# A change to a kernel

A Trainium2 kernel in Tile for eight cores. Each change is traced through the code before it is run; then its result is given, and at the end why.

## The inputs

From the reference program:

~~~python
D_MODEL = 1024
BATCH = 1
SEQ = 256
DEPTH = 2
HEAD_DIM = 64
Q_BLOCK = 128
MLA_HEADS = 4
MLA_Q_RANK = 256
MLA_KV_RANK = 128
MLA_NOPE = 64
MLA_ROPE = 32
MLA_QK = MLA_NOPE + MLA_ROPE
MLA_V = 64
ROPE_THETA = 10000.0
SWA_Q_HEADS = 8
SWA_KV_HEADS = 2
SWA_WINDOW = 128
SB_HEADS = 4
WIDTH_A = MLA_HEADS * MLA_V
WIDTH_B = SWA_Q_HEADS * HEAD_DIM
WIDTH_C = SB_HEADS * HEAD_DIM
MIX_WIDTH = WIDTH_A + WIDTH_B + WIDTH_C
COLS_A = MLA_Q_RANK + MLA_KV_RANK + MLA_ROPE
COLS_B = (SWA_Q_HEADS + 2 * SWA_KV_HEADS) * HEAD_DIM
COLS_C = 3 * SB_HEADS * HEAD_DIM
IN_COLS = COLS_A + COLS_B + COLS_C
D_FF = 2816
N_EXPERTS = 8
TOP_K = 2
D_FF_EXPERT = 3584
MOE_BLOCK = 256
N_DENSE = (DEPTH + 1) // 2
N_MOE = DEPTH // 2
RMS_EPS = 1e-6
NEG = -1e30
kernel_name = "hybrid_mla_swa_stickbreaking_moe"
_drawn_inputs = setup_float32
def setup_float32(seed: int = 0) -> dict:
    keys = jax.random.split(jax.random.key(0), 22)
    def nrm(i, shape, scale):
        return jax.random.normal(keys[i], shape, jnp.float32) * scale
    def gain(i, shape):
        return 1.0 + nrm(i, shape, 0.02)
    L = DEPTH
    return {
        "x": nrm(0, (BATCH, SEQ, D_MODEL), 1.0),
        "attn_norm_g": gain(1, (L, D_MODEL)),
        "w_in": nrm(2, (L, D_MODEL, IN_COLS), D_MODEL ** -0.5),
        "mla_cq_norm_g": gain(3, (L, MLA_Q_RANK)),
        "mla_w_uq": nrm(4, (L, MLA_Q_RANK, MLA_HEADS * MLA_QK), MLA_Q_RANK ** -0.5),
        "mla_ckv_norm_g": gain(5, (L, MLA_KV_RANK)),
        "mla_w_ukv": nrm(6, (L, MLA_KV_RANK, MLA_HEADS * (MLA_NOPE + MLA_V)), MLA_KV_RANK ** -0.5),
        "mla_qn_g": gain(7, (L, MLA_QK)),
        "mla_kn_g": gain(8, (L, MLA_QK)),
        "swa_qn_g": gain(9, (L, HEAD_DIM)),
        "swa_kn_g": gain(10, (L, HEAD_DIM)),
        "swa_sinks": nrm(11, (L, SWA_Q_HEADS), 1.0),
        "out_norm_g": gain(12, (L, MIX_WIDTH)),
        "w_out": nrm(13, (L, MIX_WIDTH, D_MODEL), MIX_WIDTH ** -0.5),
        "ffn_norm_g": gain(14, (L, D_MODEL)),
        "dense_w_gate": nrm(15, (N_DENSE, D_MODEL, D_FF), D_MODEL ** -0.5),
        "dense_w_up": nrm(16, (N_DENSE, D_MODEL, D_FF), D_MODEL ** -0.5),
        "dense_w_down": nrm(17, (N_DENSE, D_FF, D_MODEL), D_FF ** -0.5),
        "router_w": nrm(18, (N_MOE, D_MODEL, N_EXPERTS), D_MODEL ** -0.5),
        "moe_w_gate": nrm(19, (N_MOE, N_EXPERTS, D_MODEL, D_FF_EXPERT), D_MODEL ** -0.5),
        "moe_w_up": nrm(20, (N_MOE, N_EXPERTS, D_MODEL, D_FF_EXPERT), D_MODEL ** -0.5),
        "moe_w_down": nrm(21, (N_MOE, N_EXPERTS, D_FF_EXPERT, D_MODEL), D_FF_EXPERT ** -0.5),
    }
def setup_float32(seed=0):
    import zlib
    import numpy as np
    out = dict(_drawn_inputs(seed))
    spreads = {}
    factors = {'mla_cq_norm_g': 5.825,
     'mla_ckv_norm_g': 3.363,
     'mla_qn_g': 6.924,
     'mla_kn_g': 4.023,
     'swa_qn_g': 3.949,
     'swa_kn_g': 2.982,
     'ffn_norm_g': 2.784}
    for name, (base, spread) in spreads.items():
        noise = np.random.default_rng([zlib.crc32(name.encode()), seed]).standard_normal(out[name].shape)
        drawn = base * np.exp(spread * noise) if base else spread * noise
        out[name] = __import__('jax').numpy.asarray(drawn.astype(out[name].dtype))
    for name, factor in factors.items():
        out[name] = (out[name] * factor).astype(out[name].dtype)
    return out
def setup_inputs():
    return {k: jnp.asarray(v).astype(jnp.bfloat16) for k, v in setup_float32(0).items()}
~~~

## The kernel

This version passes the check below. Parts that the changes do not touch are left out, as marked.

~~~python
import numpy as np
from contextlib import ExitStack
from concourse import mybir
import concourse.bass as bass
F32 = mybir.dt.float32
F16 = mybir.dt.float16
BF = mybir.dt.bfloat16
AF = mybir.ActivationFunctionType
OP = mybir.AluOpType
AX = mybir.AxisListType
GROUP = [list(range(8))]
EPS = 1e-6
CAP = 128
NEG = -float(2 ** 99)
def input_shard_spec():
    e = ("core_a", "core_b", "hbm")
    return {
        "moe_w_gate": (None, e, None, None),
        "moe_w_up": (None, e, None, None),
        "moe_w_down": (None, e, None, None),
        "dense_w_gate": (None, None, e),
        "dense_w_up": (None, None, e),
        "dense_w_down": (None, e, None),
        "w_out": (None, None, e),
    }
def _tables():
    p = np.arange(128)
    t = {}
    C = {}
# ... lines 30 to 33 left out
    for r in range(8):
# ... lines 35 to 57 left out
        for n, a in parts.items():
            C[n] = (off, off + a.shape[1])
            off += a.shape[1]
        arrs.append(np.concatenate([np.ascontiguousarray(b16).view(np.float32)] + [a.astype(np.float32) for a in parts.values()], 1))
    glob = np.zeros((128, 256 + 128 + 128 + 256), np.float16)
    glob[:, 0:128] = np.eye(128)
# ... lines 64 to 68 left out
    glob[:, 512:768] = np.arange(1, 257)[None, :]
    return np.stack(arrs), C, off, glob
def kernel(tc, ins, outs):
    nc = tc.nc
    V, A, G, PE, SP = nc.vector, nc.scalar, nc.gpsimd, nc.tensor, nc.sync
# ... lines 74 to 81 left out
    with tc.sbuf_pool(name="per", bufs=1) as per:
        s_ps = ExitStack()
        psum = s_ps.enter_context(tc.psum_pool(name="psum", bufs=8))
        def table(name):
            tc.keep_in_program_order(A.preload_act_table_set(name))
        table("natural_log_exp_and_others")
        def ps(dt=F32, name="ps"):
            return psum.tile([128, 2048 // (4 if dt == F32 else 2)], dt, tag="ps", name=name)
        GU = [per.tile([128, 8, 512], BF, name=f"gu{i}", tag=f"gu{i}") for i in range(14)]
        s_w1, s_l0, s_l1 = ExitStack(), ExitStack(), ExitStack()
        W1p = s_w1.enter_context(tc.sbuf_pool(name="W1p", bufs=1, side="right"))
        tab = W1p.tile([128, TW], F32, name="tab")
        glb = per.tile([128, 768], F16, name="glb")
        oh8 = per.tile([128, 8], F32, name="oh8")
        id32 = per.tile([128, 128], F32, name="id32")
        id16 = glb[:, 0:128]
        x_own = per.tile([128, 2, 128], F32, name="x_own")
        epsc = per.tile([128, 1], F32, name="epsc")
        V.memset(epsc[:], EPS)
        def c(n, lo=0, hi=None):
            a, z = C[n]
            if n in ("cmask", "smask", "nmask", "swab"):
                return tab[:, 0:576].bitcast(BF)[:, a + lo:(a + hi if hi is not None else z)]
            return tab[:, a + lo:(a + hi if hi is not None else z)]
        prev = []
        def pre(out, in_, depth=4):
            d = SP.dma_start(out=out, in_=in_)
            if len(prev) >= depth:
                tc.add_manual_dep(d.ins, prev[-depth].name, mybir.DependencyInfo(mybir.DependencyClass.Sync, mybir.DependencyReason.DATA), reason="few loads in flight")
            prev.append(d.ins)
        def load_w1(pool, l):
            w1 = pool.tile([128, 8, 800], BF, name=f"w1_{l}", tag=f"BIG{l}")
            wi = ins["w_in"]
            def ld(dst0, n, src):
                f = pre if l else (lambda o, i: SP.dma_start(out=o, in_=i))
                f(w1[:, :, dst0:dst0 + n], wi[l, :, src].rearrange("(k p) c -> p k c", p=128))
# ... lines 118 to 125 left out
        def load_small(eng):
            S = {}
            gl = per.tile([128, 2, 3], BF, name="gl")
            gb = per.tile([128, 2, 320], BF, name="gb")
            snk = per.tile([128, 2], BF, name="snk")
# ... lines 131 to 133 left out
            glf = per.tile([128, 2, 3], F32, name="glf")
# ... lines 135 to 138 left out
            snf = per.tile([128, 2], F32, name="snf")
            G.tensor_scalar(out=snf[:], in0=snk[:], scalar1=-1.0, scalar2=None, op0=OP.mult)
            return glf, gb, snf
        def load_late(eng):
            go = per.tile([128, 2, 8], BF, name="go")
            og = ins["out_norm_g"]
            for l in range(2):
                eng.dma_start(out=go[0:64, l, :], in_=og[l, 256:768].rearrange("(r p) -> p r", p=64))
                eng.dma_start(out=go[64:128, l, 0:4], in_=og[l, 0:256].rearrange("(r p) -> p r", p=64))
                eng.dma_start(out=go[64:128, l, 4:8], in_=og[l, 768:1024].rearrange("(r p) -> p r", p=64))
            gf = per.tile([128, 3, 128], BF, name="gf")
            eng.dma_start(out=gf[:, 0:2, :], in_=ins["ffn_norm_g"][:, bass.ds(pid * 128, 128)].unsqueeze(0).to_broadcast([128, 2, 128]))
            eng.dma_start(out=gf[:, 2, :], in_=ins["attn_norm_g"][1:2, bass.ds(pid * 128, 128)].to_broadcast([128, 128]))
            return go, gf
        def load_uw(pool, l):
            uq = pool.tile([128, 2, 96], BF, name=f"uq_{l}")
            pre(uq[:], ins["mla_w_uq"][l, :, bass.ds(h_ * 96, 96)].rearrange("(k p) c -> p k c", p=128))
            ukv = pool.tile([128, 128], BF, name=f"ukv_{l}")
            pre(ukv[:], ins["mla_w_ukv"][l, :, bass.ds(h_ * 128, 128)])
            return uq, ukv
        def load_wo(pool, l, go, tag):
            wo = pool.tile([128, 8, 128], BF, name=f"wo_{l}", tag=tag)
            pre(wo[0:64, :, :], ins["w_out"][l, 256:768, :].rearrange("(r p) c -> p r c", p=64))
            pre(wo[64:128, 0:4, :], ins["w_out"][l, 0:256, :].rearrange("(r p) c -> p r c", p=64))
            pre(wo[64:128, 4:8, :], ins["w_out"][l, 768:1024, :].rearrange("(r p) c -> p r c", p=64))
            return wo
        def rstd(out, in_, n):
            A.activation(out, in_, AF.Ln, bias=epsc[0:out.shape[0], :], scale=1.0 / n)
            A.activation(out, out, AF.Exp, scale=-0.5)
        def allgather(out, mine, stream=None):
            with tc.collective(replica_groups=GROUP, shared_outs=[out], sems=1) as cc:
                (r,) = cc.sems
                inc = cc.remote_dma_broadcast_einops(out, mine, remote_sem=r, repeat="R p f -> S p R f")
                cc.wait_inc(r, inc, acquire=[out])
        def alltoall(out, mine):
            with tc.collective(replica_groups=GROUP, shared_outs=[out], sems=1) as cc:
                (r,) = cc.sems
                inc = cc.remote_dma_broadcast_einops(out, mine, remote_sem=r, rearrange="R P S F -> S P R F")
                cc.wait_inc(r, inc, acquire=[out])
        def bcast_row(pool, r2, name):
            p = ps(name="psR")
            for blk in range(2):
                PE.matmul(p[:, blk * 128:(blk + 1) * 128], lhsT=r2[:, blk:blk + 1].to_broadcast([128, 128]), rhs=id32[:], start=True, stop=True)
            o = pool.tile([128, 256], F32, name=name, tag="Rb")
            V.tensor_copy(o[:], p[:, 0:256])
            return o
        def ttr(out, in0, in1, op0, op1, accum, scale=1.0, init=0.0):
            V.tensor_tensor_reduce(out=out, in0=in0, in1=in1, scale=scale, scalar=init, op0=op0, op1=op1, accum_out=accum)
        def attention(pool, W, l, H, ss):
            def T(shape, dt, name, tag=None):
                return pool.tile(shape, dt, name=f"{name}_{l}", tag=f"{tag or name}_{l}")
# ... lines 190 to 193 left out
            QD = F32 if l == 0 else F16
# ... lines 195 to 205 left out
            def proj(out, hh, col, n, q, hi_only=False):
                for k in range(8):
                    for i in range(1 if hi_only else nh):
                        PE.matmul(out, lhsT=w1[:, k, col:col + n], rhs=hh[i][:, k, q], start=(k == 0 and i == 0), stop=(k == 7 and (hi_only or i == nh - 1)))
# ... lines 210 to 239 left out
            def tokmajor(blk):
                p = ps(name="psB")
                for k in range(8):
                    for i, h in enumerate(H):
                        n = 288 if i == 0 else 160
                        PE.matmul(p[:, 0:n], lhsT=h[:, k, blk * 128:(blk + 1) * 128], rhs=w1[:, k, 384:384 + n], start=(k == 0 and i == 0), stop=(k == 7 and i == nh - 1))
                psB.append(p)
            tokmajor(0)
            psD = ps(name="psD")
            for t in range(2):
                PE.matmul(psD[:, 0:1], lhsT=sqA[:, t * 128:(t + 1) * 128], rhs=glb[:, 385:386], start=(t == 0), stop=(t == 1))
            for blk in range(2):
                PE.matmul(psD[:, 1 + blk:2 + blk], lhsT=sqA[:, 256 + blk * 128:384 + blk * 128], rhs=glb[:, 256:257], start=True, stop=True)
            psQ = ps(name="psQ")
            CQ = [cqh, cql][:nh]
            CK = [ckh, ckl][:nh]
            for t in range(2):
                for i, q in enumerate(CQ):
                    PE.matmul(psQ[:, 0:96], lhsT=q[:, t, :], rhs=uq[:, t, :], start=(t == 0 and i == 0), stop=(t == 1 and i == nh - 1))
            for blk in range(2):
                for i, q in enumerate(CK):
                    PE.matmul(psQ[:, 128 + blk * 128:256 + blk * 128], lhsT=q[:, blk * 128:(blk + 1) * 128], rhs=ukv[:], start=(i == 0), stop=(i == nh - 1))
            psZ = ps(name="psZ")
            PE.matmul(psZ[:, 0:256], lhsT=kT[:, 256:384], rhs=kT[:, 0:256], start=True, stop=True)
            tokmajor(1)
            w3 = T([128, 3], F32, "w3")
            V.scalar_tensor_tensor(out=w3[:], in0=psD[:, 0:3], scalar=1.0 / 128, in1=re[:, 1, :], op0=OP.mult, op1=OP.add)
            lw = T([128, 3], F32, "lw")
            f3 = T([128, 3], F32, "f3")
            g3 = T([128, 3], F32, "g3")
            A.activation(lw[:], w3[:], AF.Ln)
            A.activation(f3[:], lw[:], AF.Exp, scale=-0.5)
            A.activation(g3[:], lw[:], AF.Exp, scale=0.5)
            az = T([128, 256], F32, "az")
            zs = T([128, 256], F32, "zs")
            A.activation(az[:], psZ[:, 0:256], AF.Abs, scale=rq8[:])
            A.activation(az[:], az[:], AF.Exp, scale=-1.0)
            A.activation(az[:], az[:], AF.Ln, bias=1.0)
            junk = T([128, 128], F32, "junk")
            S3 = T([128, 3], F32, "S3")
            A.activation(junk[:, 0:96], psQ[:, 0:96], AF.Square, accum_out=S3[:, 0:1])
            for blk in range(2):
                kn = psQ[:, 128 + blk * 128:192 + blk * 128]
                A.activation(junk[:, 0:64], kn, AF.Square, accum_out=S3[:, 1 + blk:2 + blk])
            sp2 = T([128, 2], F32, "sp2")
            n4 = T([128, 2, 2], F32, "n4")
            def sums(blk):
                pe = psB[blk][:, 0:32]
                A.activation(junk[:, 0:32], pe, AF.Square, accum_out=sp2[:, blk:blk + 1])
            sums(0)
            sums(1)
            V.tensor_tensor(out=sp2[:], in0=sp2[:], in1=w3[:, 1:3], op=OP.mult)
            rg = T([128, 2], F32, "rg")
            rr = T([128, 2], F32, "rr")
            V.tensor_tensor(out=rr[:], in0=r2, in1=r2, op=OP.mult)
            V.tensor_tensor(out=sp2[:], in0=sp2[:], in1=rr[:], op=OP.mult)
            V.tensor_tensor(out=S3[:, 1:3], in0=S3[:, 1:3], in1=sp2[:], op=OP.add)
            V.scalar_tensor_tensor(out=S3[:], in0=w3[:], scalar=96 * EPS, in1=S3[:], op0=OP.mult, op1=OP.add)
            A.activation(S3[:], S3[:], AF.Ln, scale=1.0 / 96)
            A.activation(S3[:], S3[:], AF.Exp, scale=-0.5)
            V.tensor_tensor(out=rg[:], in0=g3[:, 1:3], in1=r2, op=OP.mult)
            V.scalar_tensor_tensor(out=zs[:], in0=psZ[:, 0:256], scalar=rq8[:], in1=c("nmask"), op0=OP.mult, op1=OP.add)
            V.scalar_tensor_tensor(out=az[:], in0=zs[:], scalar=0.0, in1=az[:], op0=OP.max, op1=OP.add)
            G.tensor_tensor(out=zs[:], in0=zs[:], in1=az[:], op=OP.subtract)
            qr = T([128, 3, 96], QD, "qr")
            V.tensor_tensor(out=rg[:], in0=rg[:], in1=S3[:, 1:3], op=OP.mult)
            for blk in range(2):
                V.scalar_tensor_tensor(out=qr[:, 1 + blk, 64:96], in0=psB[blk][:, 0:32], scalar=rg[:, blk:blk + 1], in1=gb[:, l, 160:192], op0=OP.mult, op1=OP.mult)
            V.scalar_tensor_tensor(out=qr[:, 0, :], in0=psQ[:, 0:96], scalar=S3[:, 0:1], in1=gb[:, l, 0:96], op0=OP.mult, op1=OP.mult)
            rt = T([128, 3, 64], F32, "rt")
            cs = c("cs").rearrange("p (a b) -> p a b", a=3)
# ... lines 311 to 313 left out
            for blk in range(2):
                V.scalar_tensor_tensor(out=qr[:, 1 + blk, 0:64], in0=psQ[:, 128 + blk * 128:192 + blk * 128], scalar=S3[:, 1 + blk:2 + blk], in1=gb[:, l, 96:160], op0=OP.mult, op1=OP.mult)
            V.tensor_tensor(out=qr[:, :, 64:96], in0=rt[:, :, 0:32], in1=rt[:, :, 32:64], op=OP.add)
            pT = ps(QD, name="pT")
            for i in range(3):
                PE.transpose(pT[0:96, i * 128:(i + 1) * 128], qr[:, i, :], idq)
            for blk in range(2):
                for j in range(2):
                    cc_ = psB[blk][:, 32 + j * 64:96 + j * 64]
                    A.activation(junk[:, 64:128], cc_, AF.Square, accum_out=n4[:, blk, j:j + 1])
            V.scalar_tensor_tensor(out=n4[:], in0=n4[:], scalar=1.0 / 64, in1=re[:, 1, 1:3].unsqueeze(2).to_broadcast([128, 2, 2]), op0=OP.mult, op1=OP.add)
            A.activation(n4[:], n4[:], AF.Ln)
            A.activation(n4[:], n4[:], AF.Exp, scale=-0.5)
            qT = T([96, 384], QD, "qT")
            A.activation(qT[:], pT[0:96, 0:384], AF.Copy)
            spm = T([128, 256], F32, "spm")
            V.tensor_tensor(out=spm[:], in0=az[:], in1=c("smask"), op=OP.mult)
            cum = T([128, 256], F32, "cum", "sqA")
            V.tensor_tensor_scan(out=cum[:], data0=glb[:, 256:257].to_broadcast([128, 256]), data1=spm[:], initial=0.0, op0=OP.mult, op1=OP.add)
            nT = T([128, 1], F32, "nT")
            V.tensor_scalar(out=nT[:], in0=cum[:, 255:256], scalar1=-1.0, scalar2=None, op0=OP.mult)
            V.tensor_tensor(out=zs[:], in0=zs[:], in1=cum[:], op=OP.add)
            eZ = T([128, 256], F16, "eZ")
            A.activation(eZ[:], zs[:], AF.Exp, bias=nT[:])
            psS = ps(name="psS")
            PE.matmul(psS[:, 0:256], lhsT=qT[:, 0:128], rhs=qT[:, 128:384], start=True, stop=True)
            wq = T([128, 4, 64], QD, "wq")
            for blk in range(2):
                for j in range(2):
                    V.scalar_tensor_tensor(out=wq[:, blk * 2 + j, :], in0=psB[blk][:, 32 + j * 64:96 + j * 64], scalar=n4[:, blk, j:j + 1], in1=gb[:, l, 192 + j * 64:256 + j * 64], op0=OP.mult, op1=OP.mult)
            pT2 = ps(QD, name="pT2")
            for i in range(4):
                PE.transpose(pT2[0:64, i * 128:(i + 1) * 128], wq[:, i, :], idq)
            wT = T([64, 4, 128], QD, "wT")
            A.activation(wT[:], pT2[0:64, 0:512].rearrange("p (a b) -> p a b", a=4), AF.Copy)
            vs = T([128, 2, 128], F16, "vs")
            va = T([128, 2, 64], F16, "va")
            for blk in range(2):
                A.activation(vs[:, blk, :], psB[blk][:, 160:288], AF.Copy, scale=r2[:, blk:blk + 1])
                A.activation(va[:, blk, :], psQ[:, 192 + blk * 128:256 + blk * 128], AF.Copy, scale=f3[:, 1 + blk:2 + blk])
            sc = 96.0 ** -0.5
            sA = T([128, 256], F32, "sA", "spm")
            mA = T([128, 1], F32, "mA")
            lA = T([128, 1], F32, "lA")
            eA = T([128, 256], F16, "eA")
            ttr(sA[:], psS[:, 0:256], c("cmask"), OP.add, OP.min, mA[:], scale=-sc, init=3e38)
            A.activation(eA[:], sA[:], AF.Exp, bias=mA[:], scale=-1.0, accum_out=lA[:])
            V.reciprocal(out=lA[:], in_=lA[:])
            dA = T([128, 3, 128], F16, "dA")
            V.tensor_scalar(out=dA[:, 0, :], in0=id16, scalar1=lA[:], scalar2=None, op0=OP.mult)
            psW = ps(name="psW")
            PE.matmul(psW[:, 0:128], lhsT=wT[:, 0, :], rhs=wT[:, 1, :], start=True, stop=True)
            PE.matmul(psW[:, 128:384], lhsT=wT[:, 2, :], rhs=wT[:, 1::2, :], start=True, stop=True)
            sW = T([128, 384], F32, "sW", "wT")
            eW = T([128, 384], F16, "eW")
            mW = T([128, 2], F32, "mW")
            lW = T([128, 2], F32, "lW")
            kW = T([128, 2], F32, "kW")
            for j, sl in enumerate((slice(0, 128), slice(128, 384))):
                ttr(sW[:, sl], psW[:, sl], c("swab")[:, sl], OP.add, OP.min, mW[:, j:j + 1], scale=-0.125, init=nsnk)
                A.activation(eW[:, sl], sW[:, sl], AF.Exp, bias=mW[:, j:j + 1], scale=-1.0, accum_out=lW[:, j:j + 1])
            V.tensor_scalar(out=kW[:], in0=mW[:], scalar1=nsnk, scalar2=None, op0=OP.subtract)
            A.activation(kW[:], kW[:], AF.Exp)
            V.tensor_tensor(out=lW[:], in0=lW[:], in1=kW[:], op=OP.add)
            V.reciprocal(out=lW[:], in_=lW[:])
            for j in range(2):
                V.tensor_scalar(out=dA[:, 1 + j, :], in0=id16, scalar1=lW[:, j:j + 1], scalar2=None, op0=OP.mult)
            sT = T([128, 7, 128], F16, "sT")
            psOm = ps(name="psOm")
            psOw = ps(name="psOw")
            ptZ = ps(F16, name="ptZ")
            for i in range(2):
                PE.transpose(ptZ[:, i * 128:(i + 1) * 128], eZ[:, i * 128:(i + 1) * 128], id16)
            V.tensor_copy(sT[:, 2:4, :], ptZ[:, 0:256].rearrange("p (a b) -> p a b", a=2))
            for i in range(2):
                PE.matmul(psOm[64:128, 128:256], lhsT=vs[:, i, 64:128], rhs=sT[:, 2 + i, :], start=(i == 0), stop=(i == 1))
            ptA = ps(name="ptA")
            for i in range(2):
                PE.matmul(ptA[:, i * 128:(i + 1) * 128], lhsT=eA[:, i * 128:(i + 1) * 128], rhs=dA[:, 0, :], start=True, stop=True)
# ... lines 393 to 419 left out
            ev32 = pool.tile([128, 8, 132], F32, name=f"evo_{l}", tag=f"T1_{l}")
# ... lines 421 to 438 left out
        def share_h(pool, g, tag, add=None):
            hm = pool.tile([128, 2, 128], F16, name=f"hm_{tag}", tag="hm")
            pay = pool.tile([128, 130], F32, name=f"payh_{tag}", tag="payh")
            sst = pool.tile([128, 2], F32, name=f"sst_{tag}")
            pt = ps(F16, name="pth")
            for blk in range(2):
                if add is not None:
                    V.tensor_tensor(out=x_own[:, blk, :], in0=x_own[:, blk, :], in1=add[:, blk * 128:(blk + 1) * 128], op=OP.add)
                V.tensor_tensor(out=hm[:, blk, :], in0=x_own[:, blk, :], in1=g, op=OP.mult)
                A.activation(ps(name="junkx")[:, 0:128], x_own[:, blk, :], AF.Square, accum_out=sst[:, blk:blk + 1])
                PE.transpose(pt[:, blk * 128:(blk + 1) * 128], hm[:, blk, :], id16)
            V.tensor_copy(pay[:].bitcast(F16)[:, 0:256], pt[:, 0:256])
            V.tensor_copy(pay[:, 128:130], sst[:])
            ev32 = per.tile([128, 8, 130], F32, name=f"evh_{tag}", tag="T2")
            ev = ev32[:].bitcast(F16)
            allgather(ev32[:], pay[:])
            ss = pool.tile([128, 2], F32, name=f"ssh_{tag}")
            V.tensor_reduce(out=ss[:], in_=ev32[:, :, 128:130].rearrange("p r j -> p j r"), axis=AX.X, op=OP.add)
            return ev, ss
        def reduce_cols(pool, pay3, tag):
            ev3 = pool.tile([128, 8, 256], F16, name=f"ev3_{tag}", tag="T3")
            alltoall(ev3[:], pay3[:])
            px = ps(name="px")
            for R in range(8):
                PE.matmul(px[:, 0:256], lhsT=id16, rhs=ev3[:, R, :], start=(R == 0), stop=(R == 7))
            return px
        L0 = s_l0.enter_context(tc.sbuf_pool(name="L0", bufs=1, side="right"))
        xt = L0.tile([128, 2, 1024], BF, name="xt", tag="T1_0")
        xin = ins["x"][0].rearrange("(t p) d -> p t d", p=128)
        g0 = L0.tile([128, 8], BF, name="g0")
        for blk in range(2):
            SP.dma_start(out=xt[:, blk, :], in_=xin[:, blk, :])
        A.dma_start(out=glb[:], in_=glob_d[:])
        A.dma_start(out=g0[:], in_=ins["attn_norm_g"][0, :].rearrange("(k p) -> p k", p=128))
        w1_0 = load_w1(L0, 0)
        A.dma_start(out=id32[:], in_=eye_d[:])
        glf, gb, snf = load_small(G)
        uq, ukv = load_uw(L0, 0)
        pre(tab[:], tab_d[bass.ds(pid, 1), :, :].rearrange("o p f -> p (o f)"))
        xo = L0.tile([128, 2, 128], BF, name="xo")
        go, gf = load_late(G)
# ... lines 480 to 482 left out
        dg = L0.tile([128, 8, 704], BF, name="dg")
# ... lines 484 to 486 left out
        dd = L0.tile([128, 3, 1024], BF, name="dd")
# ... lines 488 to 490 left out
        rw = per.tile([128, 8, 8], BF, name="rw")
        A.dma_start(out=rw[:], in_=ins["router_w"][0].rearrange("(k p) e -> p k e", p=128))
        def load_gu(i):
            w = ins["moe_w_gate" if i % 2 == 0 else "moe_w_up"]
            for k in range(0, 8, 2):
                pre(GU[i][:, k:k + 2, :], w[0, 0, k * 128:(k + 2) * 128, (i // 2) * 512:(i // 2 + 1) * 512].rearrange("(k p) c -> p k c", p=128))
        wdin = ins["moe_w_down"][0, 0].rearrange("(f p) d -> p f d", p=128)
        D = {}
        def load_d(pool, name, hf, f0, n, tag=None):
            t = pool.tile([128, n, 512], BF, name=name, tag=tag or name)
            for f in range(0, n, 2):
                pre(t[:, f:f + 2, :], wdin[:, f0 + f:f0 + f + 2, hf * 512:(hf + 1) * 512])
            for f in range(n):
                D[hf, f0 + f] = t[:, f, :]
# ... lines 505 to 512 left out
        g0f = L0.tile([128, 8], F32, name="g0f")
        V.tensor_copy(g0f[:], g0[:])
        V.tensor_copy(x_own[:], xo[:])
        ss0 = L0.tile([128, 2], F32, name="ss0")
        idb = per.tile([128, 128], BF, name="idb")
        V.tensor_copy(idb[:], id16)
        hh = per.tile([128, 8, 256], F16, name="hh", tag="T2")
        hl = L0.tile([128, 8, 256], F16, name="hl", tag="T3")
# ... lines 521 to 530 left out
        junk0 = L0.tile([128, 1024], BF, name="junk0", tag="wT_0")
        for blk in range(2):
            A.activation(junk0[:], xt[:, blk, :], AF.Square, accum_out=ss0[:, blk:blk + 1])
        attention(L0, W0, 0, [hh, hl], ss0[:])
        ev, ss = share_h(L0, gf[:, 0, :], "f0")
# ... lines 536 to 539 left out
        act = L0.tile([128, 3, 256], F16, name="act", tag="wT_0")
        for f, fs in enumerate(sizes):
            pg, pu = ps(name="pg"), ps(name="pu")
# ... lines 543 to 545 left out
            t = L0.tile([128, 256], F32, name=f"ffg{f}", tag=("zs_0", "az_0", "spm_0")[f])
# ... lines 547 to 550 left out
        pay3 = L0.tile([128, 8, 256], F16, name="pay3", tag="BIG0")
        for blk in range(2):
            for hf in range(2):
                py = ps(name="py")
# ... lines 555 to 558 left out
                if hf == 0:
                    V.tensor_scalar(out=dst, in0=src, scalar1=ss[:, blk:blk + 1], scalar2=None, op0=OP.mult)
                else:
                    A.activation(dst, src, AF.Copy, scale=ss[:, blk:blk + 1])
        px = reduce_cols(L0, pay3, "f0")
        ev1, ss1 = share_h(per, gf[:, 2, :], "a1", add=px)
        s_l0.close()
        L1a = tc.sbuf_pool(name="L1a", bufs=1)
# ... lines 567 to 571 left out
        attention(A1, W1, 1, [ev1[:, :, 0:256]], ss1[:])
        V.tensor_copy(oh8[:], c("oh"))
        s_a1.close()
        s_w1.close()
        M = s_l1.enter_context(tc.sbuf_pool(name="M", bufs=1))
        load_d(M, "D1b", 1, 8, 8)
        hm = M.tile([128, 2, 128], F16, name="hm_m")
        ev, ss = share_h(per, gf[:, 1, :], "m")
        rm = M.tile([128, 2], F32, name="rm")
        rstd(rm[:], ss[:], 1024)
        s_ps.close()
        psum = s_ps.enter_context(tc.psum_pool(name="psm", bufs=1))
        def pm(tag, dt=F32, name="pm"):
            return psum.tile([128, 2048 // (4 if dt == F32 else 2)], dt, tag=tag, name=name)
        pgu = [pm(f"g{i}", name=f"pgu{i}") for i in range(3)]
        for t in pgu:
            V.memset(t[:], 0.0)
        pl = pm("m", name="pl")
        for blk in range(2):
            for k in range(8):
                PE.matmul(pl[:, blk * 8:blk * 8 + 8], lhsT=ev[:, k, blk * 128:(blk + 1) * 128], rhs=rw[:, k, :], start=(k == 0), stop=(k == 7))
        def small(name, shape=(2, 8), dt=F32):
            return M.tile([128] + list(shape), dt, name=name)
        lg, top, msk, gte = small("lg"), small("top"), small("msk"), small("gte")
        nm1, den = small("nm1", (2,)), small("den", (2,))
        m16 = small("m16", dt=F16)
        for blk in range(2):
            V.tensor_scalar(out=lg[:, blk, :], in0=pl[:, blk * 8:blk * 8 + 8], scalar1=rm[:, blk:blk + 1], scalar2=None, op0=OP.mult)
            V.max(out=top[:, blk, :], in_=lg[:, blk, :])
            V.tensor_scalar(out=m16[:, blk, :], in0=lg[:, blk, :], scalar1=top[:, blk, 1:2], scalar2=None, op0=OP.is_ge)
        U = glb[:, 128:256]
        ones = glb[:, 256:384]
        pp = pm("y3", name="pp")
        for blk in range(2):
            PE.matmul(pp[:, 16:24], lhsT=ones, rhs=m16[:, blk, :], start=(blk == 0), stop=(blk == 1))
        PE.matmul(pp[:, 0:8], lhsT=U, rhs=m16[:, 0, :], start=True, stop=True)
        PE.matmul(pp[:, 8:16], lhsT=ones, rhs=m16[:, 0, :], start=True, stop=False)
        PE.matmul(pp[:, 8:16], lhsT=U, rhs=m16[:, 1, :], start=False, stop=True)
        pos = small("pos", (3, 8))
        V.tensor_copy(pos[:, 2, :], pp[:, 16:24])
        V.scalar_tensor_tensor(out=pos[:, 0:2, :], in0=pp[:, 0:16].rearrange("p (a e) -> p a e", a=2), scalar=1.0, in1=m16[:], op0=OP.add, op1=OP.mult)
        own3 = small("own3", (3, 8))
        ow = small("ow", (3,))
        V.tensor_tensor(out=own3[:], in0=pos[:], in1=oh8[:].unsqueeze(1).to_broadcast([128, 3, 8]), op=OP.mult)
        V.tensor_reduce(out=ow[:], in_=own3[:], axis=AX.X, op=OP.add)
        iota = glb[:, 512:768]
        P = small("P", (2, 256), BF)
        for blk in range(2):
            V.tensor_scalar(out=P[:, blk, :], in0=iota, scalar1=ow[:, blk:blk + 1], scalar2=None, op0=OP.is_equal)
        cnt = small("cnt", (2,), mybir.dt.int32)
        mx = small("mx", (1,))
        G.tensor_scalar(out=cnt[:, 0:1], in0=ow[:, 2:3], scalar1=1.0, scalar2=None, op0=OP.max)
        V.tensor_reduce(out=mx[:], in_=pos[:, 2, :], axis=AX.X, op=OP.max)
        V.tensor_scalar(out=mx[:], in0=mx[:], scalar1=128.5, scalar2=127.0, op0=OP.is_ge, op1=OP.mult)
        V.tensor_scalar(out=cnt[:, 1:2], in0=mx[:], scalar1=1.0, scalar2=None, op0=OP.add)
        cv = nc.values_load(cnt[0:1, 0:1], engines=[mybir.EngineType.PE], min_val=1, max_val=256)
        cv2 = nc.values_load(cnt[0:1, 1:2], engines=[mybir.EngineType.PE], min_val=1, max_val=128)
        sreg, sreg2 = PE.shape_register(0), PE.shape_register(1)
        PE.move_shape([sreg], [[(1, cv)]])
        PE.move_shape([sreg2], [[(1, cv2)]])
        def dyn(ap, reg=sreg):
            return ap.shape_from_register(reg)
        hn = M.tile([128, 2, 1024], BF, name="hn")
        for blk in range(2):
            pt = pm(f"y{blk}", F16, name="ptm")
            for k in range(8):
                PE.transpose(pt[:, k * 128:(k + 1) * 128], ev[:, k, blk * 128:(blk + 1) * 128], id16)
            for hf in range(2):
                A.activation(hn[:, blk, hf * 512:(hf + 1) * 512], pt[:, hf * 512:(hf + 1) * 512], AF.Copy, scale=rm[:, blk:blk + 1])
        hs = M.tile([128, 8, 256], BF, name="hs")
        for k in range(0, 8, 2):
            pg = pm(("y2", "m", "y0", "y1")[k // 2], name="pgat")
            V.memset(pg[:], 0.0)
            for kk in range(2):
                for blk in range(2):
                    PE.matmul(dyn(pg[:, kk * 256:(kk + 1) * 256]), lhsT=hn[:, blk, (k + kk) * 128:(k + kk + 1) * 128], rhs=dyn(P[:, blk, :]), start=(blk == 0), stop=(blk == 1))
            dst = hs[:, k:k + 2, :].rearrange("p a b -> p (a b)")
            if k % 4 == 0:
                V.tensor_copy(dst, pg[:])
            else:
                A.activation(dst, pg[:], AF.Copy)
        V.tensor_scalar(out=nm1[:], in0=top[:, :, 0], scalar1=-1.0, scalar2=None, op0=OP.mult)
        V.tensor_tensor(out=den[:], in0=top[:, :, 1], in1=nm1[:], op=OP.add)
        A.activation(den[:], den[:], AF.Exp)
        for blk in range(2):
            A.activation(gte[:, blk, :], lg[:, blk, :], AF.Exp, bias=nm1[:, blk:blk + 1])
        table("silu_and_others")
        V.tensor_scalar(out=den[:], in0=den[:], scalar1=1.0, scalar2=None, op0=OP.add)
        V.reciprocal(out=den[:], in_=den[:])
        for blk in range(2):
            V.tensor_scalar(out=gte[:, blk, :], in0=gte[:, blk, :], scalar1=den[:, blk:blk + 1], scalar2=None, op0=OP.mult)
        aT = M.tile([128, 28, 256], BF, name="aT")
        PgT = M.tile([128, 2, 8, 256], BF, name="PgT")
        def slot_map(e):
            pt = pm("m", BF, name="ptg")
            for blk in range(2):
                Pg = M.tile([128, 256], BF, name=f"Pg{e}{blk}", tag=f"Pg{blk}")
                G.tensor_scalar(out=Pg[:], in0=iota, scalar1=pos[:, blk, e:e + 1], scalar2=gte[:, blk, e:e + 1], op0=OP.is_equal, op1=OP.mult)
                for sb in range(2):
                    PE.transpose(pt[:, sb * 256 + blk * 128:sb * 256 + (blk + 1) * 128], Pg[:, sb * 128:(sb + 1) * 128], idb[:])
            A.activation(PgT[:, :, e, :], pt[:, 0:512].rearrange("p (s t) -> p s t", s=2), AF.Copy)
        for f in range(28):
            p = pgu[f % 3]
            for i in range(2):
                for k in range(8):
                    PE.matmul(dyn(p[:, i * 256:(i + 1) * 256]), lhsT=GU[(f // 4) * 2 + i][:, k, (f % 4) * 128:(f % 4 + 1) * 128], rhs=dyn(hs[:, k, :]), start=(k == 0), stop=(k == 7))
            st = M.tile([128, 256], F16, name=f"st{f}", tag=f"st{f % 3}")
            A.activation(st[:], p[:, 0:256], AF.Silu)
            V.tensor_tensor(out=aT[:, f, :], in0=st[:], in1=p[:, 256:512], op=OP.mult)
            if f % 3 == 2 and f // 3 < 8:
                slot_map(f // 3)
        load_d(per, "D1c", 1, 16, 8, "gu0")
        load_d(per, "D1d", 1, 24, 4, "gu1")
        yT = per.tile([128, 8, 256], BF, name="yT", tag="gu2")
        y = per.tile([128, 8, 2, 128], BF, name="y", tag="gu3")
        for hf in range(2):
            yp = [pm(f"y{hf * 2 + j}", name="yp") for j in range(2)]
            for t in yp:
                V.memset(t[:], 0.0)
            for f in range(28):
                for d in range(4):
                    PE.matmul(dyn(yp[d // 2][:, (d % 2) * 256:(d % 2 + 1) * 256]), lhsT=D[hf, f][:, d * 128:(d + 1) * 128], rhs=dyn(aT[:, f, :]), start=(f == 0 and d % 2 == 0), stop=(f == 27), skip_group_check=True)
            V.tensor_copy(yT[:, hf * 4:hf * 4 + 2, :].rearrange("p a b -> p (a b)"), yp[0][:])
            A.activation(yT[:, hf * 4 + 2:hf * 4 + 4, :].rearrange("p a b -> p (a b)"), yp[1][:], AF.Copy)
            pt = pm(f"g{hf}", BF, name="pty")
            for d in range(4):
                for sb in range(2):
                    PE.transpose(pt[:, d * 256 + sb * 128:d * 256 + (sb + 1) * 128], yT[:, hf * 4 + d, sb * 128:(sb + 1) * 128], idb[:])
            for j in range(2):
                dst = y[:, hf * 4 + j * 2:hf * 4 + j * 2 + 2].rearrange("p a s b -> p (a s b)")
                if j == 0:
                    V.tensor_copy(dst, pt[:, 0:512])
                else:
                    A.activation(dst, pt[:, 512:1024], AF.Copy)
        ey = per.tile([128, 8, 256], BF, name="ey", tag="gu4")
        alltoall(ey[:], y[:].rearrange("p r s b -> p r (s b)"))
        xf = M.tile([128, 2, 128], BF, name="xf")
        px = pm("m", name="px")
        for blk in range(2):
            for sb in range(2):
# ... lines 712 to 716 left out
        V.tensor_tensor(out=xf[:], in0=x_own[:], in1=px[:, 0:256].rearrange("p (a b) -> p a b", a=2), op=OP.add)
        ef = per.tile([128, 8, 256], BF, name="ef", tag="gu5")
        allgather(ef[:], xf[:].rearrange("p b c -> p (b c)"))
        eo = per.tile([128, 2, 8, 128], BF, name="eo", tag="gu6")
        outv = outs[0][0].rearrange("(t p) c -> p t c", p=128)
        for blk in range(2):
# ... lines 723 to 727 left out
~~~

## The check

Each version is built for the chip and then run in the instruction-level simulator with its race detector on. The run must end, and the outputs must be finite and agree with the reference within bounds. A version can fail by a data race, a semaphore race, a deadlock, NaN or inf, wrong values, a read of memory that it has not written, or a refusal by the build. The simulator fills memory that was never written with NaN and refuses most reads of bytes that still belong to an earlier tile. Tile gives a tile its slot at its first write; tiles of one tag take their slots in the order in which the code first writes them, while other ready work may be reordered; a deadlock over slots is found when the kernel is built.

## Change 1, to the kernel above

~~~diff
--- before.py
+++ after.py
@@ -82,11 +82,13 @@
     with tc.sbuf_pool(name="per", bufs=1) as per:
         s_ps = ExitStack()
         psum = s_ps.enter_context(tc.psum_pool(name="psum", bufs=8))
+        pstag = ["ps"]
         def table(name):
             tc.keep_in_program_order(A.preload_act_table_set(name))
         table("natural_log_exp_and_others")
         def ps(dt=F32, name="ps"):
-            return psum.tile([128, 2048 // (4 if dt == F32 else 2)], dt, tag="ps", name=name)
+            pstag.append(pstag.pop(0))
+            return psum.tile([128, 2048 // (4 if dt == F32 else 2)], dt, tag=pstag[-1], name=name)
         GU = [per.tile([128, 8, 512], BF, name=f"gu{i}", tag=f"gu{i}") for i in range(14)]
         s_w1, s_l0, s_l1 = ExitStack(), ExitStack(), ExitStack()
         W1p = s_w1.enter_context(tc.sbuf_pool(name="W1p", bufs=1, side="right"))
@@ -267,40 +269,46 @@
             lw = T([128, 3], F32, "lw")
             f3 = T([128, 3], F32, "f3")
             g3 = T([128, 3], F32, "g3")
+            junk = T([128, 128], F32, "junk")
+            S3 = T([128, 3], F32, "S3")
+            sp2 = T([128, 2], F32, "sp2")
+            n4 = T([128, 2, 2], F32, "n4")
+            rr = T([128, 2], F32, "rr")
+            V.tensor_tensor(out=rr[:], in0=r2, in1=r2, op=OP.mult)
+            V.tensor_tensor(out=rr[:], in0=rr[:], in1=w3[:, 1:3], op=OP.mult)
+            def sums(blk):
+                for j in range(2):
+                    A.activation(junk[:, 64:128], psB[blk][:, 32 + j * 64:96 + j * 64], AF.Square, accum_out=n4[:, blk, j:j + 1])
+                A.activation(junk[:, 0:32], psB[blk][:, 0:32], AF.Square, accum_out=sp2[:, blk:blk + 1])
+            sums(0)
+            A.activation(junk[:, 0:96], psQ[:, 0:96], AF.Square, accum_out=S3[:, 0:1])
+            for blk in range(2):
+                A.activation(junk[:, 0:64], psQ[:, 128 + blk * 128:192 + blk * 128], AF.Square, accum_out=S3[:, 1 + blk:2 + blk])
             A.activation(lw[:], w3[:], AF.Ln)
-            A.activation(f3[:], lw[:], AF.Exp, scale=-0.5)
             A.activation(g3[:], lw[:], AF.Exp, scale=0.5)
+            sums(1)
+            V.scalar_tensor_tensor(out=n4[:], in0=n4[:], scalar=1.0 / 64, in1=re[:, 1, 1:3].unsqueeze(2).to_broadcast([128, 2, 2]), op0=OP.mult, op1=OP.add)
+            A.activation(n4[:], n4[:], AF.Ln)
+            A.activation(n4[:], n4[:], AF.Exp, scale=-0.5)
+            V.tensor_tensor(out=sp2[:], in0=sp2[:], in1=rr[:], op=OP.mult)
+            V.tensor_tensor(out=S3[:, 1:3], in0=S3[:, 1:3], in1=sp2[:], op=OP.add)
+            V.scalar_tensor_tensor(out=S3[:], in0=w3[:], scalar=96 * EPS, in1=S3[:], op0=OP.mult, op1=OP.add)
+            A.activation(S3[:], S3[:], AF.Ln, scale=1.0 / 96)
+            A.activation(S3[:], S3[:], AF.Exp, scale=-0.5)
+            wq = T([128, 4, 64], QD, "wq")
+            for blk in range(2):
+                for j in range(2):
+                    V.scalar_tensor_tensor(out=wq[:, blk * 2 + j, :], in0=psB[blk][:, 32 + j * 64:96 + j * 64], scalar=n4[:, blk, j:j + 1], in1=gb[:, l, 192 + j * 64:256 + j * 64], op0=OP.mult, op1=OP.mult)
+            pT2 = ps(QD, name="pT2")
+            for i in range(4):
+                PE.transpose(pT2[0:64, i * 128:(i + 1) * 128], wq[:, i, :], idq)
             az = T([128, 256], F32, "az")
             zs = T([128, 256], F32, "zs")
             A.activation(az[:], psZ[:, 0:256], AF.Abs, scale=rq8[:])
             A.activation(az[:], az[:], AF.Exp, scale=-1.0)
             A.activation(az[:], az[:], AF.Ln, bias=1.0)
-            junk = T([128, 128], F32, "junk")
-            S3 = T([128, 3], F32, "S3")
-            A.activation(junk[:, 0:96], psQ[:, 0:96], AF.Square, accum_out=S3[:, 0:1])
-            for blk in range(2):
-                kn = psQ[:, 128 + blk * 128:192 + blk * 128]
-                A.activation(junk[:, 0:64], kn, AF.Square, accum_out=S3[:, 1 + blk:2 + blk])
-            sp2 = T([128, 2], F32, "sp2")
-            n4 = T([128, 2, 2], F32, "n4")
-            def sums(blk):
-                pe = psB[blk][:, 0:32]
-                A.activation(junk[:, 0:32], pe, AF.Square, accum_out=sp2[:, blk:blk + 1])
-            sums(0)
-            sums(1)
-            V.tensor_tensor(out=sp2[:], in0=sp2[:], in1=w3[:, 1:3], op=OP.mult)
             rg = T([128, 2], F32, "rg")
-            rr = T([128, 2], F32, "rr")
-            V.tensor_tensor(out=rr[:], in0=r2, in1=r2, op=OP.mult)
-            V.tensor_tensor(out=sp2[:], in0=sp2[:], in1=rr[:], op=OP.mult)
-            V.tensor_tensor(out=S3[:, 1:3], in0=S3[:, 1:3], in1=sp2[:], op=OP.add)
-            V.scalar_tensor_tensor(out=S3[:], in0=w3[:], scalar=96 * EPS, in1=S3[:], op0=OP.mult, op1=OP.add)
-            A.activation(S3[:], S3[:], AF.Ln, scale=1.0 / 96)
-            A.activation(S3[:], S3[:], AF.Exp, scale=-0.5)
             V.tensor_tensor(out=rg[:], in0=g3[:, 1:3], in1=r2, op=OP.mult)
-            V.scalar_tensor_tensor(out=zs[:], in0=psZ[:, 0:256], scalar=rq8[:], in1=c("nmask"), op0=OP.mult, op1=OP.add)
-            V.scalar_tensor_tensor(out=az[:], in0=zs[:], scalar=0.0, in1=az[:], op0=OP.max, op1=OP.add)
-            G.tensor_tensor(out=zs[:], in0=zs[:], in1=az[:], op=OP.subtract)
             qr = T([128, 3, 96], QD, "qr")
             V.tensor_tensor(out=rg[:], in0=rg[:], in1=S3[:, 1:3], op=OP.mult)
             for blk in range(2):
@@ -317,15 +325,13 @@
             pT = ps(QD, name="pT")
             for i in range(3):
                 PE.transpose(pT[0:96, i * 128:(i + 1) * 128], qr[:, i, :], idq)
-            for blk in range(2):
-                for j in range(2):
-                    cc_ = psB[blk][:, 32 + j * 64:96 + j * 64]
-                    A.activation(junk[:, 64:128], cc_, AF.Square, accum_out=n4[:, blk, j:j + 1])
-            V.scalar_tensor_tensor(out=n4[:], in0=n4[:], scalar=1.0 / 64, in1=re[:, 1, 1:3].unsqueeze(2).to_broadcast([128, 2, 2]), op0=OP.mult, op1=OP.add)
-            A.activation(n4[:], n4[:], AF.Ln)
-            A.activation(n4[:], n4[:], AF.Exp, scale=-0.5)
+            V.scalar_tensor_tensor(out=zs[:], in0=psZ[:, 0:256], scalar=rq8[:], in1=c("nmask"), op0=OP.mult, op1=OP.add)
+            V.scalar_tensor_tensor(out=az[:], in0=zs[:], scalar=0.0, in1=az[:], op0=OP.max, op1=OP.add)
+            G.tensor_tensor(out=zs[:], in0=zs[:], in1=az[:], op=OP.subtract)
             qT = T([96, 384], QD, "qT")
             A.activation(qT[:], pT[0:96, 0:384], AF.Copy)
+            wT = T([64, 4, 128], QD, "wT")
+            V.tensor_copy(wT[:], pT2[0:64, 0:512].rearrange("p (a b) -> p a b", a=4))
             spm = T([128, 256], F32, "spm")
             V.tensor_tensor(out=spm[:], in0=az[:], in1=c("smask"), op=OP.mult)
             cum = T([128, 256], F32, "cum", "sqA")
@@ -337,15 +343,10 @@
             A.activation(eZ[:], zs[:], AF.Exp, bias=nT[:])
             psS = ps(name="psS")
             PE.matmul(psS[:, 0:256], lhsT=qT[:, 0:128], rhs=qT[:, 128:384], start=True, stop=True)
-            wq = T([128, 4, 64], QD, "wq")
-            for blk in range(2):
-                for j in range(2):
-                    V.scalar_tensor_tensor(out=wq[:, blk * 2 + j, :], in0=psB[blk][:, 32 + j * 64:96 + j * 64], scalar=n4[:, blk, j:j + 1], in1=gb[:, l, 192 + j * 64:256 + j * 64], op0=OP.mult, op1=OP.mult)
-            pT2 = ps(QD, name="pT2")
-            for i in range(4):
-                PE.transpose(pT2[0:64, i * 128:(i + 1) * 128], wq[:, i, :], idq)
-            wT = T([64, 4, 128], QD, "wT")
-            A.activation(wT[:], pT2[0:64, 0:512].rearrange("p (a b) -> p a b", a=4), AF.Copy)
+            psW = ps(name="psW")
+            PE.matmul(psW[:, 0:128], lhsT=wT[:, 0, :], rhs=wT[:, 1, :], start=True, stop=True)
+            PE.matmul(psW[:, 128:384], lhsT=wT[:, 2, :], rhs=wT[:, 1::2, :], start=True, stop=True)
+            A.activation(f3[:], lw[:], AF.Exp, scale=-0.5)
             vs = T([128, 2, 128], F16, "vs")
             va = T([128, 2, 64], F16, "va")
             for blk in range(2):
@@ -361,9 +362,6 @@
             V.reciprocal(out=lA[:], in_=lA[:])
             dA = T([128, 3, 128], F16, "dA")
             V.tensor_scalar(out=dA[:, 0, :], in0=id16, scalar1=lA[:], scalar2=None, op0=OP.mult)
-            psW = ps(name="psW")
-            PE.matmul(psW[:, 0:128], lhsT=wT[:, 0, :], rhs=wT[:, 1, :], start=True, stop=True)
-            PE.matmul(psW[:, 128:384], lhsT=wT[:, 2, :], rhs=wT[:, 1::2, :], start=True, stop=True)
             sW = T([128, 384], F32, "sW", "wT")
             eW = T([128, 384], F16, "eW")
             mW = T([128, 2], F32, "mW")
@@ -576,16 +574,18 @@
         M = s_l1.enter_context(tc.sbuf_pool(name="M", bufs=1))
         load_d(M, "D1b", 1, 8, 8)
         hm = M.tile([128, 2, 128], F16, name="hm_m")
-        ev, ss = share_h(per, gf[:, 1, :], "m")
-        rm = M.tile([128, 2], F32, name="rm")
-        rstd(rm[:], ss[:], 1024)
         s_ps.close()
         psum = s_ps.enter_context(tc.psum_pool(name="psm", bufs=1))
         def pm(tag, dt=F32, name="pm"):
             return psum.tile([128, 2048 // (4 if dt == F32 else 2)], dt, tag=tag, name=name)
         pgu = [pm(f"g{i}", name=f"pgu{i}") for i in range(3)]
-        for t in pgu:
+        pgat = pgu + [pm("y2", name="pgat")]
+        for t in pgat:
             V.memset(t[:], 0.0)
+        pstag[:] = ["m", "y3"]
+        ev, ss = share_h(per, gf[:, 1, :], "m")
+        rm = M.tile([128, 2], F32, name="rm")
+        rstd(rm[:], ss[:], 1024)
         pl = pm("m", name="pl")
         for blk in range(2):
             for k in range(8):
@@ -595,10 +595,10 @@
         lg, top, msk, gte = small("lg"), small("top"), small("msk"), small("gte")
         nm1, den = small("nm1", (2,)), small("den", (2,))
         m16 = small("m16", dt=F16)
-        for blk in range(2):
-            V.tensor_scalar(out=lg[:, blk, :], in0=pl[:, blk * 8:blk * 8 + 8], scalar1=rm[:, blk:blk + 1], scalar2=None, op0=OP.mult)
+        V.tensor_tensor(out=lg[:], in0=pl[:, 0:16].rearrange("p (a e) -> p a e", a=2), in1=rm[:].unsqueeze(2).to_broadcast([128, 2, 8]), op=OP.mult)
+        for blk in range(2):
             V.max(out=top[:, blk, :], in_=lg[:, blk, :])
-            V.tensor_scalar(out=m16[:, blk, :], in0=lg[:, blk, :], scalar1=top[:, blk, 1:2], scalar2=None, op0=OP.is_ge)
+        V.tensor_tensor(out=m16[:], in0=lg[:], in1=top[:, :, 1:2].to_broadcast([128, 2, 8]), op=OP.is_ge)
         U = glb[:, 128:256]
         ones = glb[:, 256:384]
         pp = pm("y3", name="pp")
@@ -607,28 +607,24 @@
         PE.matmul(pp[:, 0:8], lhsT=U, rhs=m16[:, 0, :], start=True, stop=True)
         PE.matmul(pp[:, 8:16], lhsT=ones, rhs=m16[:, 0, :], start=True, stop=False)
         PE.matmul(pp[:, 8:16], lhsT=U, rhs=m16[:, 1, :], start=False, stop=True)
-        pos = small("pos", (3, 8))
-        V.tensor_copy(pos[:, 2, :], pp[:, 16:24])
-        V.scalar_tensor_tensor(out=pos[:, 0:2, :], in0=pp[:, 0:16].rearrange("p (a e) -> p a e", a=2), scalar=1.0, in1=m16[:], op0=OP.add, op1=OP.mult)
-        own3 = small("own3", (3, 8))
-        ow = small("ow", (3,))
-        V.tensor_tensor(out=own3[:], in0=pos[:], in1=oh8[:].unsqueeze(1).to_broadcast([128, 3, 8]), op=OP.mult)
-        V.tensor_reduce(out=ow[:], in_=own3[:], axis=AX.X, op=OP.add)
+        cnt = small("cnt", (1,), mybir.dt.int32)
+        cnt2 = small("cnt2", (1,), mybir.dt.int32)
+        cf = small("cf", (2,))
+        j8 = small("j8", (2, 8))
+        ttr(j8[:, 0, :], pp[:, 16:24], oh8[:], OP.mult, OP.add, cf[:, 0:1])
+        V.tensor_scalar(out=cnt[:, 0:1], in0=cf[:, 0:1], scalar1=1.0, scalar2=None, op0=OP.max)
+        pos = small("pos", (2, 8))
+        V.scalar_tensor_tensor(out=pos[:], in0=pp[:, 0:16].rearrange("p (a e) -> p a e", a=2), scalar=1.0, in1=m16[:], op0=OP.add, op1=OP.mult)
+        ow = small("ow", (2,))
         iota = glb[:, 512:768]
         P = small("P", (2, 256), BF)
         for blk in range(2):
+            ttr(j8[:, blk, :], pos[:, blk, :], oh8[:], OP.mult, OP.add, ow[:, blk:blk + 1])
+        for blk in range(2):
             V.tensor_scalar(out=P[:, blk, :], in0=iota, scalar1=ow[:, blk:blk + 1], scalar2=None, op0=OP.is_equal)
-        cnt = small("cnt", (2,), mybir.dt.int32)
-        mx = small("mx", (1,))
-        G.tensor_scalar(out=cnt[:, 0:1], in0=ow[:, 2:3], scalar1=1.0, scalar2=None, op0=OP.max)
-        V.tensor_reduce(out=mx[:], in_=pos[:, 2, :], axis=AX.X, op=OP.max)
-        V.tensor_scalar(out=mx[:], in0=mx[:], scalar1=128.5, scalar2=127.0, op0=OP.is_ge, op1=OP.mult)
-        V.tensor_scalar(out=cnt[:, 1:2], in0=mx[:], scalar1=1.0, scalar2=None, op0=OP.add)
         cv = nc.values_load(cnt[0:1, 0:1], engines=[mybir.EngineType.PE], min_val=1, max_val=256)
-        cv2 = nc.values_load(cnt[0:1, 1:2], engines=[mybir.EngineType.PE], min_val=1, max_val=128)
         sreg, sreg2 = PE.shape_register(0), PE.shape_register(1)
         PE.move_shape([sreg], [[(1, cv)]])
-        PE.move_shape([sreg2], [[(1, cv2)]])
         def dyn(ap, reg=sreg):
             return ap.shape_from_register(reg)
         hn = M.tile([128, 2, 1024], BF, name="hn")
@@ -640,8 +636,7 @@
                 A.activation(hn[:, blk, hf * 512:(hf + 1) * 512], pt[:, hf * 512:(hf + 1) * 512], AF.Copy, scale=rm[:, blk:blk + 1])
         hs = M.tile([128, 8, 256], BF, name="hs")
         for k in range(0, 8, 2):
-            pg = pm(("y2", "m", "y0", "y1")[k // 2], name="pgat")
-            V.memset(pg[:], 0.0)
+            pg = pgat[k // 2]
             for kk in range(2):
                 for blk in range(2):
                     PE.matmul(dyn(pg[:, kk * 256:(kk + 1) * 256]), lhsT=hn[:, blk, (k + kk) * 128:(k + kk + 1) * 128], rhs=dyn(P[:, blk, :]), start=(blk == 0), stop=(blk == 1))
@@ -660,13 +655,18 @@
         V.reciprocal(out=den[:], in_=den[:])
         for blk in range(2):
             V.tensor_scalar(out=gte[:, blk, :], in0=gte[:, blk, :], scalar1=den[:, blk:blk + 1], scalar2=None, op0=OP.mult)
+        V.tensor_reduce(out=cf[:, 1:2], in_=pp[:, 16:24], axis=AX.X, op=OP.max)
+        V.tensor_scalar(out=cf[:, 1:2], in0=cf[:, 1:2], scalar1=128.5, scalar2=127.0, op0=OP.is_ge, op1=OP.mult)
+        V.tensor_scalar(out=cnt2[:], in0=cf[:, 1:2], scalar1=1.0, scalar2=None, op0=OP.add)
+        cv2 = nc.values_load(cnt2[0:1, 0:1], engines=[mybir.EngineType.PE], min_val=1, max_val=128)
+        PE.move_shape([sreg2], [[(1, cv2)]])
         aT = M.tile([128, 28, 256], BF, name="aT")
         PgT = M.tile([128, 2, 8, 256], BF, name="PgT")
         def slot_map(e):
             pt = pm("m", BF, name="ptg")
             for blk in range(2):
                 Pg = M.tile([128, 256], BF, name=f"Pg{e}{blk}", tag=f"Pg{blk}")
-                G.tensor_scalar(out=Pg[:], in0=iota, scalar1=pos[:, blk, e:e + 1], scalar2=gte[:, blk, e:e + 1], op0=OP.is_equal, op1=OP.mult)
+                V.tensor_scalar(out=Pg[:], in0=iota, scalar1=pos[:, blk, e:e + 1], scalar2=gte[:, blk, e:e + 1], op0=OP.is_equal, op1=OP.mult)
                 for sb in range(2):
                     PE.transpose(pt[:, sb * 256 + blk * 128:sb * 256 + (blk + 1) * 128], Pg[:, sb * 128:(sb + 1) * 128], idb[:])
             A.activation(PgT[:, :, e, :], pt[:, 0:512].rearrange("p (s t) -> p s t", s=2), AF.Copy)
@@ -687,7 +687,7 @@
         for hf in range(2):
             yp = [pm(f"y{hf * 2 + j}", name="yp") for j in range(2)]
             for t in yp:
-                V.memset(t[:], 0.0)
+                tc.keep_in_program_order(V.memset(t[:], 0.0))
             for f in range(28):
                 for d in range(4):
                     PE.matmul(dyn(yp[d // 2][:, (d % 2) * 256:(d % 2 + 1) * 256]), lhsT=D[hf, f][:, d * 128:(d + 1) * 128], rhs=dyn(aT[:, f, :]), start=(f == 0 and d % 2 == 0), stop=(f == 27), skip_group_check=True)
~~~

### Trace

1. The diff, in order.
- `pstag`: `ps()` rotates a list and uses its last entry as the PSUM tag.
- Attention, statistics: `junk`, `S3`, `sp2`, `n4`, `rr` move up. `sums` also takes the four Squares into `n4`. `wq`, `pT2` and its transposes move ahead of `az`; the zs/az/G group moves behind the `pT` transposes.
- `wT` is now copied by VectorE, after `qT`.
- `psW` moves up behind `psS`; `f3` moves behind it.
- MoE start: `share_h(..., "m")` moves behind the new pool `psm`, with tags "m" and "y3". `pgat` = g0, g1, g2, y2, zeroed early.
- Router: `lg` and `m16` become single `tensor_tensor` instructions. `cnt`, `ow` and `pos` are reworked with `ttr`; new tiles are `cf`, `j8`, `cnt2`.
- Gather: the per-k memset goes.
- `cnt2`, `cv2` and `move_shape([sreg2])` come later.
- `Pg` goes from G to V; the `yp` memsets go under `keep_in_program_order`.

2. `pstag.append(pstag.pop(0))` with `["ps"]` leaves `["ps"]`, so every call before the switch has tag "ps" as before. After `pstag[:] = ["m", "y3"]` call 1 gives m, call 2 y3, call 3 m. `ps` looks `psum` up in the enclosing scope when called, and `psum` is rebound before `share_h`, so the tiles come from `psm` and not from the closed pool.

3. Is there a slot cycle in `share_h`? Call 1 is `pt` (m), call 2 the first `junkx` (y3), call 3 the second `junkx` (m again, with bufs=1).
- In code order `pt` is first written by the transpose of blk 0, and the second `junkx` by the Square of blk 1. So `pt` owns m first, and that Square needs `pt` released.
- The remaining accessors of `pt` are the blk 1 transpose, which needs `hm[:, 1, :]` from VectorE, and `V.tensor_copy(pay[:].bitcast(F16)[:, 0:256], pt[:, 0:256])`. Neither needs `sst` or the second Square.
- The copy that does need it, `pay[:, 128:130]` from `sst`, stands after the `pt` copy. ScalarE waits; PE and VectorE finish `pt`; the slot is freed; the Square runs. No cycle: the `pt` copy closes it.

4. Later owners of the tags.
- m: `pth`, `junkx`, `pl`, `ptg` x8, `px`.
- y3: `junkx`, `pp`, `yp` of hf=1.
- y2: `pgat[3]`, `yp` of hf=1.
- y0, y1: `ptm`, `yp` of hf=0.
- g0, g1: `pgu`, `pty`.

The tags are g0 to g2, y0 to y3 and m: eight banks, all of PSUM. `pp` now lives to the late `tensor_reduce` into `cf[:, 1:2]`, long before hf=1. Apart from `pth` and the second `junkx`, which step 3 covers, each holder's last accessor precedes the next tag owner without needing it.

5. PSUM slots in attention. Printed first writes up to psW: psB0, psD, psQ, psZ, psB1, pT2, pT, psS, psW. That is nine against eight buffers.
- psD is done after `w3`; pT2 after the `wT` copy; pT after `qT`; psZ after `zs`. All of these stand before the `psW` matmul and none needs psW.
- psB and psQ stay live until `vs` and `va`, which need `f3` and `r2`, not psW.

So psW finds a slot. The tiles of the left-out lines before psB0 keep their place ahead of the change.

6. Reads before writes in the moved statistics.
- `sums(0)` reads `psB[0]`, and `sums(1)` stands after `tokmajor(1)`.
- `n4[:, blk, j:j+1]` takes four accumulators, all four before its stt. `S3` columns 0, 1 and 2 are all accumulated before the add.
- `rr` = r2·r2·w3[1:3], then `sp2 *= rr`: the same product as the old two multiplications.
- `lw` is written once, so the late `f3` = exp(-0.5·lw) keeps its value, and `va` follows it.
- `rg` needs `g3` and `S3`; both are earlier.
- `junk` is reused by ScalarE only, and nothing reads it.

7. Does moving zs/az change a value? `az` gets Abs, Exp, Ln; then zs = psZ·rq8 + nmask; then az = max(zs,0)+az; then G subtracts. `spm` reads `az` after that, and `zs + cum` comes after the G instruction. The order among the dependent instructions is the old one.

8. `wT` and the shared tag. `sW` has tag wT_l; its first write, `ttr(sW[:, sl], ...)`, follows both psW matmuls, the only readers of `wT`. `act` and `junk0` keep their order. The copy of pT2 by VectorE has one PSUM input of dtype QD and an SBUF output, which the Trainium skill's PSUM page permits (any dtype for reads at element alignment).

9. `pgat` zeroing, now once and early. For k=0 `pg = pgat[0]`: matmuls write `dyn` columns 0..cv-1 of each 256 half; columns cv..255 hold the memset's 0, so the whole-bank copy into `hs` reads written data. k=2, 4, 6 use pgat[1], pgat[2], pgat[3], each once.
- Then `pgu[0]` is reused at f=0. Does it carry gather values in? The Silu reads all 256 columns; columns below cv are rewritten with start at k=0, and those above were never touched by the gather, which uses the same `sreg`. They are still zero.
- Groups in the bank run one after another (i=0 for all k, then i=1), so a start that clears the bank's bits, as the Trainium skill's PSUM page describes, ends no open group.
- f=3 and f=27 reuse g0 in the same way. Tile orders the early ScalarE and VectorE reads of the gather banks before f's writes.

10. Router operands.
- `lg`: one PSUM input `pl[:, 0:16]`, and `rm` broadcast [128,2,8], matching shapes. `m16`: `top[:, :, 1:2]` broadcast over 8 against `lg`; `V.max` has filled both blocks before it.
- `ttr(j8[:, 0, :], pp[:, 16:24], oh8[:], mult, add, cf[:, 0:1])` gives the sum of count·onehot, starting from init 0 with scale 1: the old `ow[:, 2]`. `oh8` is copied from the table before `s_w1.close()`.
- `cnt` = max(count, 1) as int32. `ow` comes from `pos` times `oh8` per block, the old reduce. `pos` loses only row 2, whose readers now read `pp[:, 16:24]`.
- `j8[:, 0, :]` is written twice by VectorE and never read.

11. `cnt2`: max over the eight counts, `is_ge` 128.5, times 127, plus 1, giving 1 or 128, inside `max_val=128`. `cf[:, 1:2]` is written by the reduce before it is read. `move_shape([sreg2])` precedes the gate/up loop. The printed dyn calls all default to `sreg`; a use of `sreg2` could stand only in lines 712–716, left out, and those come later.

12. `Pg` on VectorE: two float32 pointer scalars of one dtype, as the Trainium skill's VectorE page requires, F16 in and BF out. Its two slots are freed by the transposes. No wait is lost, since Tile derives the new one.

13. Could the kept `yp` memsets close a cycle? hf=0 needs y0, y1, free after the `hn` activations; earlier VectorE work (aT, Pg) does not need `yp`. hf=1 needs y2 (free after the k=6 copy) and y3 (free after the late reduce); the VectorE copies of hf=0 before it need only hf=0 matmuls. No cycle. The start flags of those matmuls are unchanged.

14. Weighing: no fault was followed to an end. The riskiest new access is the second `junkx` in tag m while `pt` still holds it; the copy of `pt` into `pay`, independent of that Square, frees the slot. The left-out PSUM users in attention and the builder's handling of a kept memset leave some doubt. The forecast is a pass.

Verdict before the run: it passes the check (chance of passing: 85 in 100).

### Result

The version passed the check.

## Why change 1 passed

A near version read memory that it had not written, or went out of bounds:

~~~text
concourse.bass_interp.WorkerFailure: Worker process crashed during simulation: 1 (exit code 1), 2 (exit code 1), 3 (exit code 1), 4 (exit code 1), 5 (exit code 1), 6 (exit code 1), 7 (exit code 1), 8 (exit code 1)
Worker 1 raised RuntimeError: Attempt to read data for psum tensor pgat_1280 (id: 75) accessed memory that's potentially conflicting with
- py_774 (line 89, id: 37)
- psC_894 (line 89, id: 45)
- psS_1026 (line 89, 
~~~

From that version to this one:

~~~diff
--- before.py
+++ after.py
@@ -83,9 +83,11 @@
         s_ps = ExitStack()
         psum = s_ps.enter_context(tc.psum_pool(name="psum", bufs=8))
+        pstag = ["ps"]
         def table(name):
             tc.keep_in_program_order(A.preload_act_table_set(name))
         table("natural_log_exp_and_others")
         def ps(dt=F32, name="ps"):
-            return psum.tile([128, 2048 // (4 if dt == F32 else 2)], dt, tag="ps", name=name)
+            pstag.append(pstag.pop(0))
+            return psum.tile([128, 2048 // (4 if dt == F32 else 2)], dt, tag=pstag[-1], name=name)
         GU = [per.tile([128, 8, 512], BF, name=f"gu{i}", tag=f"gu{i}") for i in range(14)]
         s_w1, s_l0, s_l1 = ExitStack(), ExitStack(), ExitStack()
@@ -573,7 +575,4 @@
         load_d(M, "D1b", 1, 8, 8)
         hm = M.tile([128, 2, 128], F16, name="hm_m")
-        ev, ss = share_h(per, gf[:, 1, :], "m")
-        rm = M.tile([128, 2], F32, name="rm")
-        rstd(rm[:], ss[:], 1024)
         s_ps.close()
         psum = s_ps.enter_context(tc.psum_pool(name="psm", bufs=1))
@@ -581,4 +580,11 @@
             return psum.tile([128, 2048 // (4 if dt == F32 else 2)], dt, tag=tag, name=name)
         pgu = [pm(f"g{i}", name=f"pgu{i}") for i in range(3)]
+        pgat = pgu + [pm("y2", name="pgat")]
+        for t in pgat:
+            V.memset(t[:], 0.0)
+        pstag[:] = ["m", "y3"]
+        ev, ss = share_h(per, gf[:, 1, :], "m")
+        rm = M.tile([128, 2], F32, name="rm")
+        rstd(rm[:], ss[:], 1024)
         pl = pm("m", name="pl")
         for blk in range(2):
@@ -631,5 +637,5 @@
         hs = M.tile([128, 8, 256], BF, name="hs")
         for k in range(0, 8, 2):
-            pg = pm(("y2", "m", "y0", "y1")[k // 2], name="pgat")
+            pg = pgat[k // 2]
             for kk in range(2):
                 for blk in range(2):
~~~

The riskiest place is the gather into `pg`. The matmuls write through `dyn(pg[:, kk * 256:(kk + 1) * 256])`, so of each 256-column half only the first `cv` columns are stored, while `V.tensor_copy(dst, pg[:])` or `A.activation(dst, pg[:], AF.Copy)` reads the whole bank.

The original kernel covered the rest with `V.memset(pg[:], 0.0)` in the loop. This version drops that line but takes `pg` from `pgat`, whose four tiles, `pgu` and "y2", are zeroed once by `for t in pgat`.

The near version made a fresh tile per `k` with `pm(("y2", "m", "y0", "y1")[k // 2], name="pgat")` and had no memset before the gather. Its run refused a read of `pgat_1280` that may conflict with `py_774`, `psC_894` and a `psS` tile, left by the closed pool. The message does not name the reading instruction, but in the printed code only the two whole-bank copies read columns of `pg` that the matmuls did not write.

The rule, that most reads may not touch bytes still belonging to an earlier tile, comes from the check and the message.

Reusing the first three banks as `pgu` is sound: gather and gate/up both use `sreg`, so columns from `cv` up stay zero and lower ones are rewritten with `start=(k == 0)`.

On a chip. No chip run of this version is shown, and a pass in the simulator leaves that open.

The trace in hindsight. The forecast was right. Step 9 decided it: the columns from `cv` to 255 keep the early zeros, each `pgat` tile serves one `k`, and the reuse as `pgu` leaves those columns zero. The recounts hold: call order m, y3, m in `share_h`; nine PSUM tiles against eight buffers; eight tags for eight banks.

The near version's message bears out step 9's stress on the memset. The pass settles for the simulator the doubts of step 14 about the tiles in the left-out attention lines and the kept `yp` memsets. Step 5 on those tiles and step 11 on a `sreg2` use rested partly on left-out lines.

To carry over. When a memset is moved or dropped around matmuls whose output length comes from a shape register, check that every column the later full-bank read takes was written under that same tile, and that later reuses of the tile keep the unwritten tail valid.
